# A change to a kernel

A Trainium2 kernel in Tile. Each change is traced through the code before it is run; then its result is given, and at the end why.

## The inputs

From the reference program:

~~~python
D_MODEL = 1024
BATCH = 1
SEQ = 512
DEPTH = 1
CHUNK = 64
QBLK = 128
N_MIXERS = 4
N_MEM = 256
ATT_HEADS = 16
ATT_HD = D_MODEL // ATT_HEADS
ML_HEADS = 4
ML_DK = D_MODEL // 2 // ML_HEADS
ML_DV = D_MODEL // ML_HEADS
GLA_HEADS = 4
GLA_DK = D_MODEL // 2 // GLA_HEADS
GLA_DV = D_MODEL // GLA_HEADS
GLA_RANK = 16
GLA_TAU = 16.0
XA_HEADS = 4
XA_HD = D_MODEL // XA_HEADS
D_FF = 2816
CONV_W = 3
DN_ALPHA = (2.0 * DEPTH) ** 0.25
DN_BETA = (8.0 * DEPTH) ** -0.25
LN_EPS = 1e-5
RMS_EPS = 1e-6
FOX_F_BIAS = 2.0
ML_F_BIAS = 3.0
SB_IN = 3 * D_MODEL
FOX_IN = 3 * D_MODEL + ATT_HEADS
ML_WIDTHS = [ML_HEADS * ML_DK, ML_HEADS * ML_DK, ML_HEADS * ML_DV, ML_HEADS * ML_DV, ML_HEADS, ML_HEADS]
GLA_WIDTHS = [GLA_HEADS * GLA_DK, GLA_HEADS * GLA_DK, GLA_HEADS * GLA_DV, GLA_HEADS * GLA_DV, GLA_RANK]
F32 = jnp.float32
HEAD_A = 64
N_HEADS_A = 8
C_A = N_HEADS_A * HEAD_A
R_DECAY = 64
R_ICLR = 64
R_VRES = 32
GN_EPS = HEAD_A * 1e-5
C_B = 512
C_C = 512
N_POOL_GROUPS = 4
def setup_inputs(seed=0):
    out = dict(first_inputs(seed))
    for name, value in second_inputs(seed + 1).items():
        if name != "x":
            out[name + "_2"] = value
    return out
def setup_inputs(seed=0):
    import zlib
    import numpy as np
    out = dict(_drawn_inputs(seed))
    spreads = {}
    factors = {'ffn_conv_b': 4.148,
     'rwkv_w_up_2': 28.766,
     'rwkv_a0_2': 4.333,
     'rwkv_k_k_2': 13.595,
     'rwkv_gn_b_2': 7.606,
     'rwkv_k_a_2': 2.693}
    for name, (base, spread) in spreads.items():
        noise = np.random.default_rng([zlib.crc32(name.encode()), seed]).standard_normal(out[name].shape)
        drawn = base * np.exp(spread * noise) if base else spread * noise
        out[name] = __import__('jax').numpy.asarray(drawn.astype(out[name].dtype))
    for name, factor in factors.items():
        out[name] = (out[name] * factor).astype(out[name].dtype)
    return out
~~~

## The kernel

This version passes the check below. Parts that the changes do not touch are left out, as marked.

~~~python
import math
import functools
from contextlib import ExitStack
import concourse.bass as bass
import concourse.tile as tile
from concourse import mybir
from concourse._compat import with_exitstack
from concourse.masks import make_identity
F32 = mybir.dt.float32
F32R = mybir.dt.float32r
I32 = mybir.dt.int32
AF = mybir.ActivationFunctionType
ALU = mybir.AluOpType
PSUM = bass.MemoryType.PSUM
P = 128
S = 512
D = 1024
KC = D // P
NT = S // P
M = 256
HD = 64
CH = 64
NCH = S // CH
NPAIR = 8
FF = 2816
NF = FF // P
ALPHA = 2.0 ** 0.25
LN_EPS = 1e-5
RMS_EPS = 1e-6
MAGIC = 0x5F3759DF
COLS = {}
_at = 0
for _n, _w in (("ffw0", 2 * NF), ("ffw1", 2 * NF), ("ffw2", 2 * NF), ("ffb", 2 * NF), ("mu", 17), ("w0", 4), ("a0", 4),
               ("k_k", 4), ("k_a", 4), ("r_k", 4), ("gn_w", 4), ("gn_b", 4), ("cw0", 4), ("cw1", 4), ("cw2", 4),
               ("pool_scale", 4), ("inv", 16)):
    COLS[_n] = _at
    _at += _w
C0 = float(math.exp(-0.5))
GN_EPS = 64e-5
def f32(ap):
    return ap.bitcast(F32)
class Split:
    def __init__(self, hi, lo):
        self.hi, self.lo = hi, lo
WAIT = {
    "quant": 1550, "turn1": 9, "turn2": 6, "sn0": 1, "sn1": 4, "sn2": 3, "sn3": 3, "st0": 5, "st1": 4, "st2": 5, "st3": 4,
    "gate": 4, "p1": 2, "p2": 5, "p3": 4, "p4": 3, "ac": 2, "tk": 2, "inv": 1, "invn": 2, "pw0": 4, "pw1": 4,
    "pw2": 6, "pw3": 7, "mx": 4, "ysp": 1, "gl": 1, "xc": 10, "x1": 1, "x2": 2, "x3": 2, "so": 2, "mp": 2, "pp": 1,
    "ss": 2, "us": 3, "ye": 4, "yo": 3, "yt": 1, "at0": 1, "at1": 1, "at2": 1, "at3": 1, "at4": 1,
    "at5": 2, "mh0": 2, "mh1": 3, "mh2": 1, "mh3": 2, "mh4": 1, "mix": 2, "as7": 2, "qa": 1650, "as": 1,
}
@with_exitstack
def model_kernel(ctx: ExitStack, tc: tile.TileContext, a: dict, out: bass.AP, dbg: dict):
    nc = tc.nc
    stop = dbg.get("stop")
    V, G, A, T = nc.vector, nc.gpsimd, nc.scalar, nc.tensor
    ctx.enter_context(tc.manual_schedule())
    const = ctx.enter_context(tc.tile_pool(name="const", bufs=1))
    wp = ctx.enter_context(tc.tile_pool(name="wp", bufs=1))
    big = ctx.enter_context(tc.tile_pool(name="big", bufs=1))
    sm = ctx.enter_context(tc.tile_pool(name="sm", bufs=1))
    psp = ctx.enter_context(tc.tile_pool(name="psp", bufs=1, space=PSUM))
    ALLS = slice(None)
    tok = lambda t: slice(t * P, (t + 1) * P)
    rows = lambda c: slice(32 * c, 32 * c + 32)
    hrow = lambda e: slice(HD * e, HD * e + HD)
    c3 = lambda x: x.rearrange("p (c t) -> p c t", t=CH)
    def bank(tag, name, shape=None):
        return psp.tile(shape or [P, S], F32, tag=tag, bufs={"g": 3, "a": 2, "b": 2, "c": 1}[tag], name=name)
    def bigt(name, shape, dt=F32R):
        return big.tile(shape, dt, tag="B", bufs=5, name=name)
    def big_split(name, shape):
        return Split(bigt(name + "h", shape), bigt(name + "l", shape))
    def sub(s, *idx):
        return Split(s.hi[idx], s.lo[idx])
    units = []
    spare_units = set()
    loaded, conved, taken, ringed, freed = [0], [0], [0], [0], [0]
    raws, ready, spare = {}, {}, []
    RAW, CONV = 2, 4
    raw_of = [lambda: wp.tile([P, 1024], F32, tag="wr", bufs=RAW, name="wr")]
    ahead, lo_ring = [3], [V]
    def w_load():
        i = loaded[0]
        if i >= len(units) or i >= conved[0] + RAW * len(raw_of):
            return False
        raws[i] = raw_of[i % len(raw_of)]()
        u = units[i]
        nc.sync.dma_start(raws[i] if len(u.shape) == 2 else raws[i].rearrange("p (k m) -> p k m", m=M), u)
        loaded[0] += 1
        return True
    def w_conv():
        i = conved[0]
        if i >= loaded[0]:
            return False
        if i in spare_units:
            if not spare:
                return False
            w = spare.pop(0)
            lo_of = V
        elif ringed[0] >= freed[0] + CONV:
            return False
        else:
            w = Split(wp.tile([P, 1024], F32R, tag="wh", bufs=CONV, name="wh"),
                      wp.tile([P, 1024], F32R, tag="wl", bufs=CONV, name="wl"))
            ringed[0] += 1
            lo_of = lo_ring[0]
        raw = raws.pop(i)
        A.copy(w.hi, raw)
        lo_of.tensor_tensor(w.lo, raw, f32(w.hi), ALU.subtract)
        ready[i] = w
        conved[0] += 1
        return True
    def w_take():
        i = taken[0]
        taken[0] += 1
        while i not in ready:
            w_load()
            if not w_conv():
                assert i in ready, "no room for the weights"
        return ready.pop(i)
    def w_done(n=1):
        freed[0] += n
    def pump():
        w_load()
        if conved[0] < taken[0] + ahead[0]:
            w_conv()
        w_load()
    def view(w, k, n):
        return Split(w.hi.rearrange("p (k n) -> p k n", k=k, n=n), w.lo.rearrange("p (k n) -> p k n", k=k, n=n))
    back = []
    clock = [0]
    wait = dict(WAIT, **dbg.get("wait", {}))
    quant = [wait["qa"]]
    def tick():
        for b in list(back):
            if b[1] > 0:
                b[1] -= 1
                continue
            try:
                b[1] = (next(b[0]) or 1) - 1
            except StopIteration:
                back.remove(b)
        pump()
    def drain():
        while back:
            tick()
    def until(done):
        while not done():
            tick()
    def beside(gen, wait=0):
        back.append([gen, wait])
    def together(*gens):
        left = [[g, 0] for g in gens]
        while left:
            for b in list(left):
                if b[1] > 0:
                    b[1] -= 1
                    continue
                try:
                    b[1] = (next(b[0]) or 1) - 1
                except StopIteration:
                    left.remove(b)
            if left:
                yield
    def mm(ps, l, r, start, stop):
        T.matmul(ps, l, r, start=start, stop=stop)
        clock[0] += max(r.shape[-1], 256) / 2.4
        if clock[0] >= quant[0]:
            clock[0] = 0
            return True
        return False
    def mm3(ps, pairs, start=True, stop=True, ticks=True):
        n = len(pairs)
        for z in range(3):
            for j, (l, r) in enumerate(pairs):
                due = mm(ps, (l.hi, l.hi, l.lo)[z], (r.hi, r.lo, r.hi)[z], start=start and z == 0 and j == 0,
                         stop=stop and z == 2 and j == n - 1)
                if due and ticks:
                    tick()
    def split_from(ps, hi, lo):
        A.copy(hi, ps)
        V.tensor_tensor(lo, ps, f32(hi), ALU.subtract)
    def split_to(x, hi, lo, eng=G):
        A.copy(hi, x)
        eng.tensor_tensor(lo, x, f32(hi), ALU.subtract)
        return Split(hi, lo)
    def gemm_T(ps, w, x, t0=0, t1=S):
        wv = view(w, KC, P)
        mm3(ps, [(sub(wv, ALLS, k), sub(x, ALLS, k, slice(t0, t1))) for k in range(KC)])
    def chunk(x, n=S, tag="g"):
        ps = bank(tag, "ps_chunk")
        gemm_T(ps[:, 0:n], w_take(), x, 0, n)
        w_done()
        return ps
    def chunks_by_halves(tags, x):
        pss = [bank(t, "ps_lead") for t in tags]
        ws = [w_take() for _ in tags]
        for ps, w in zip(pss, ws):
            gemm_T(ps[:, 0:256], w, x, 0, 256)
        def rest(ps, w):
            until(lambda: len(turned) == NT)
            gemm_T(ps[:, 256:S], w, x, 256, S)
            w_done()
            return ps
        return [functools.partial(rest, ps, w) for ps, w in zip(pss, ws)]
    def rsqrt(v, eps, fill=()):
        fill = list(fill)
        n = v.shape[1]
        new = lambda name: sm.tile([P, n], F32, tag=f"rs{n}", bufs=12, name=name)
        ve, nv, y, t = new("rs_v"), new("rs_n"), new("rs_y"), new("rs_t")
        V.tensor_scalar(ve, v, eps, None, ALU.add)
        V.tensor_scalar(nv, v, eps, -0.5, ALU.add, ALU.mult)
        V.tensor_scalar(y.bitcast(I32), ve.bitcast(I32), -0.5, float(MAGIC), ALU.mult, ALU.add)
        for _ in range(3):
            if n == 1:
                V.scalar_tensor_tensor(t, y, nv, y, ALU.mult, ALU.mult)
            else:
                V.tensor_tensor(t, y, y, ALU.mult)
                V.tensor_tensor(t, t, nv, ALU.mult)
            if fill:
                fill.pop(0)()
            V.scalar_tensor_tensor(y, t, 1.5, y, ALU.add, ALU.mult)
            if fill:
                fill.pop(0)()
        while fill:
            fill.pop(0)()
        return y
    def col(name, j=0, n=1):
        o = COLS[name] + j
        return colp[:, o:o + n]
    def row_param(make, src, name):
        t = make(name, [P, D])
        nc.sync.dma_start(t, src.partition_broadcast(P))
        return t
    parts = [(0, 14), (14, 22)]
    KEEP_AT = NF - 2
    POOLS = (3, 2, 1, 0)
    def rows_units(name, *steps):
        for n, cs in steps:
            for c in cs:
                if n:
                    spare_units.add(len(units))
                units.append(a[name][n, c])
    MEM_AT = 6
    for hp in range(NPAIR):
        if hp == MEM_AT:
            for u in range(2):
                spare_units.add(len(units))
                units.append(a["memT"][4 * u:4 * u + 4].rearrange("k p m -> p k m"))
        qk = [a["w_qk"][hp], a["w_qk"][NPAIR + hp]]
        v = lambda g: [a["w_v"][g, 0], a["w_v"][g, 1]]
        units += qk + v(0) if hp == 0 else qk + v((hp + 1) // 2) if hp % 2 and hp < 7 else qk
    units += [a["w_xk"][c] for c in range(8)]
    rows_units("w_o", (0, range(4)), (1, range(4)))
    units += [a["w_xv"][n, c] for n in range(2) for c in range(4)]
    units += [a["w_xq"][c] for c in range(8)]
    rows_units("w_xo", (0, range(3)), (1, range(3)), (0, [3]), (1, [3]))
    for f0, f1 in parts:
        for c in range(f0, f1):
            if c == KEEP_AT:
                rows_units("w_dn", (1, range(f0 // 2, f1 // 2)))
            units += [a["w_ff"][j] for j in (c, NF + c)]
        if f1 == NF:
            rows_units("w_dn", (0, range(f0 // 2, f1 // 2)))
        else:
            units += [a["w_dn"][n, c] for n in range(2) for c in range(f0 // 2, f1 // 2)]
    units += [a["w_in"][16]]
    units += [a["w_in"][4 * n + p] for p in (0, 1) for n in range(3)]
    units += [a["w_in"][c + i] for i in range(4) for c in (21, 25, 17, 29)]
    merge_units = lambda n: [u for d in range(0, 8, 2)
                             for u in (a["w_in"][41 + 8 * n + d], a["w_br"][n, d // 2], a["w_in"][42 + 8 * n + d])]
    units += merge_units(1)
    units += [a["w_in"][4 * n + p] for p in (2, 3) for n in range(3)]
    units += [a["w_in"][c + i] for i in POOLS for c in (33, 37)]
    units += [a["w_in"][12 + p] for p in (0, 1)]
    units += merge_units(2)
    units += [a["w_in"][12 + p] for p in (2, 3)]
    units += [a["w_in"][41 + d] for d in range(KC)] + [a["w_br"][0, d] for d in range(4)]
    rows_units("w_out", (1, range(4)), (0, range(4)))
    xT = big_split("xT", [P, KC, S])
    yT = big_split("yT", [P, NPAIR, S])
    x_raw = {}
    at_ctx = ExitStack()
    at = at_ctx.enter_context(tc.tile_pool(name="at", bufs=1))
    def att(tag, bufs, name, shape=None, dt=F32):
        return at.tile(shape or [P, S], dt, tag=tag, bufs=bufs, name=name)
    def load_x(k):
        x_raw[k] = att("w", 5, "xr")
        nc.sync.dma_start(x_raw[k], a["xT"][k])
    def conv_x(k):
        xr = x_raw.pop(k)
        A.copy(xT.hi[:, k], xr)
        V.tensor_tensor(xT.lo[:, k], xr, f32(xT.hi[:, k]), ALU.subtract)
    om = const.tile([P, 17], F32, name="om")
    oka = const.tile([P, 4], F32, name="oka")
    bd1 = const.tile([P, 2, HD], F32, name="bd1")
    bd1r = const.tile([P, 2, HD], F32R, name="bd1r")
    wup = const.tile([P, 512], F32, name="wup")
    def small_constants():
        V.tensor_scalar(om, col("mu", 0, 17), -1.0, 1.0, ALU.mult, ALU.add)
        V.tensor_scalar(oka, col("k_a", 0, 4), -1.0, 1.0, ALU.mult, ALU.add)
        nc.sync.dma_start(wup[0:64], a["w_up"])
        nc.sync.dma_start(wup[64:128], a["a_up"])
        G.memset(bd1, 0.0)
        for e in range(2):
            G.memset(bd1[hrow(e), e], 1.0)
        G.tensor_copy(bd1r, bd1)
    raw2 = [wp.tile([P, 1024], F32, tag="wr", bufs=RAW, name="wr") for _ in range(2)]
    first = [Split(wp.tile([P, 1024], F32R, tag="wh", bufs=CONV, name="wh"),
                   wp.tile([P, 1024], F32R, tag="wl", bufs=CONV, name="wl")) for _ in range(2)]
    def first_load(c, o):
        nc.sync.dma_start(raw2[c][:, o], units[c][:, o])
    def first_conv(c, o):
        A.copy(first[c].hi[:, o], raw2[c][:, o])
        V.tensor_tensor(first[c].lo[:, o], raw2[c][:, o], f32(first[c].hi[:, o]), ALU.subtract)
    FIRST = [(0, slice(0, 256)), 0, (1, slice(0, 256)), 1, (0, slice(256, 1024)), 2, (1, slice(256, 1024)), 3, 4, 5, 6, 7]
    order = [f for f in FIRST if f not in (5, 6, 7)]
    for f in order:
        load_x(f) if isinstance(f, int) else first_load(*f)
    for f in FIRST:
        if isinstance(f, int):
            conv_x(f)
            if f + 5 < KC:
                load_x(f + 5)
        else:
            first_conv(*f)
    for n in (loaded, conved, ringed):
        n[0] = 2
    ready.update(enumerate(first))
    colp = const.tile([P, a["cols"].shape[1]], F32, name="colp")
    nc.sync.dma_start(colp, a["cols"])
    ident = const.tile([P, P], F32, name="ident")
    make_identity(nc, ident)
    masks = at.tile([P, 3, S], F32, name="masks")
    G.memset(masks, 0.0)
    for m, o in [(0, 0), (0, 384), (1, 384), (2, 128), (2, 384)]:
        G.affine_select(out=masks[:, m, o:o + P], in_=masks[:, m, o:o + P], pattern=[[-1, P]],
                        compare_op=ALU.is_gt, fill=1.0, base=0, channel_multiplier=1)
    def qk_tile(name):
        return att("qk", 7, name, dt=F32R)
    k_lo = [at.tile([P, S], F32R, name=f"kl{e}") for e in range(2)]
    for e in range(2):
        A.mul(k_lo[e][hrow(1 - e)], masks[hrow(1 - e), 0], 0.0)
    def gemm_q(ps=None):
        if ps is None:
            ps = chunk(xT)
        q = [qk_tile("q") for _ in range(2)]
        for e in range(2):
            A.copy(q[e][hrow(e)], ps[hrow(e)])
        for e in range(2):
            own = hrow(e)
            V.tensor_tensor(q[e][hrow(1 - e)], ps[own], f32(q[e][own]), ALU.subtract)
        return q
    def gemm_k(ps=None):
        if ps is None:
            ps = chunk(xT)
        k = [Split(qk_tile("kh"), lo) for lo in k_lo]
        for o in range(2):
            for e in range(2):
                A.copy(k[e].hi[hrow((e + o) % 2)], ps[hrow(e)])
        for e in range(2):
            own = hrow(e)
            V.tensor_tensor(k[e].lo[own], ps[own], f32(k[e].hi[own]), ALU.subtract)
        return k
    vws = []
    def gemm_v(vs, t):
        if not vws:
            vws.extend(view(w_take(), 4, 256) for _ in range(2))
        ps = bank("g", "ps_v", [P, 2, 2, HD])
        mm3(ps.rearrange("p a b d -> p (a b d)"),
            [(sub(xT, ALLS, k, tok(t)), sub(vws[k // 4], ALLS, k % 4)) for k in range(KC)])
        if t == NT - 1:
            vws.clear()
            w_done(2)
        v = att("v", 8, "v", [P, 2, 4, HD], F32R)
        A.copy(v[:, :, 0::3, :], ps)
        V.tensor_tensor(v[:, :, 1:3, :], ps, f32(v[:, :, 0::3, :]), ALU.subtract)
        vs.append(v)
    def attention(hp, q, k, vs):
        w, wT = {}, {}
        def scores(ps, e, i, o):
            n = (i + 1) * P
            for z, part in enumerate((k[e].hi, k[e].lo)):
                T.matmul(ps[:, o:o + n], q[e][:, tok(i)], part[:, 0:n], start=z == 0, stop=z == 1)
        def weights_of(pss, m):
            keep = att("keep", 2, "keep")
            n = S // len(pss)
            for j, ps in enumerate(pss):
                A.activation(keep[:, j * n:(j + 1) * n], ps[:, 0:n], AF.Sigmoid, scale=-0.125)
            r = att("r", 2, "r")
            V.tensor_tensor_scan(r[:, ::-1], keep[:, ::-1], masks[:, m, ::-1], 1.0, ALU.mult, ALU.max)
            t = att("w", 5, "w")
            G.tensor_tensor(t[:, 0:S - 1], r[:, 1:S], r[:, 0:S - 1], ALU.subtract)
            zero = {0: t[:, 127:512:384], 1: t[:, 511:512], 2: t[:, 255:512:256]}[m]
            G.memset(zero, 0.0)
            return t
        def group(parts):
            ps = bank("b", "ps_t", [P, 4, P])
            s = Split(att("wth", 5, "wth", dt=F32R), att("wtl", 5, "wtl", dt=F32R))
            for n, (e, i, j) in enumerate(parts):
                src, o = w[e, i]
                T.transpose(ps[:, n], src[:, o + j * P:o + (j + 1) * P], ident)
                wT.setdefault((e, j), (s, n))
            split_from(ps.rearrange("p a b -> p (a b)"), s.hi, s.lo)
        pss = [bank("a", "ps_s") for _ in range(2)]
# ... lines 407 to 422 left out
        def values(e):
            ps = bank("ca"[e], "ps_o")
            for j in range(4):
                s, n = wT[e, j]
                wid = (4 - j) * P
                lhs = vs[j][:, hp % 2, 2 * e:2 * e + 2, :].rearrange("p a d -> p (a d)")
                for z, part in enumerate((s.hi, s.lo)):
                    T.matmul(ps[:, j * P:S], lhs, part[:, n * P:n * P + wid],
                             start=(j == 0 and z == 0), stop=(j == 3 and z == 1))
            own, oth = hrow(e), hrow(1 - e)
            A.copy(tmp[own], ps[oth])
            V.tensor_tensor(y[own], ps[own], tmp[own], ALU.add)
# ... lines 435 to 446 left out
        split_to(y, yT.hi[:, hp], yT.lo[:, hp])
    memT = bigt("memT", [P, 2, KC, M])
    memT = Split(memT[:, 0], memT[:, 1])
    for u in range(2):
        spare.append(Split(*[x[:, 4 * u:4 * u + 4].rearrange("p k m -> p (k m)") for x in (memT.hi, memT.lo)]))
    vs = {0: [], 1: [], 2: [], 3: []}
    for hp in range(NPAIR):
# ... lines 454 to 462 left out
        else:
            pss = [bank("g", "ps_chunk") for _ in range(2)]
            ws = [view(w_take(), KC, P) for _ in range(2)]
            for c in range(KC):
                for ps, w in zip(pss, ws):
                    mm3(ps, [(sub(w, ALLS, c), sub(xT, ALLS, c))], start=c == 0, stop=c == KC - 1)
            w_done(2)
            q, k = gemm_q(pss[0]), gemm_k(pss[1])
        if hp == 0:
# ... lines 472 to 479 left out
    small_constants()
    quant[0] = wait["quant"]
    kT = bigt("kT", [P, 2, KC, M])
    kT = Split(kT[:, 0], kT[:, 1])
    hres = bigt("hres", [P, NT, D], F32)
    for t in range(NT):
        nc.sync.dma_start(hres[:, t], a["x"][t])
    for c in range(KC):
        ps = chunk(memT, M)
        split_from(ps[:, 0:M], kT.hi[:, c], kT.lo[:, c])
    drain()
    def dump(tiles):
        for k, t in enumerate(tiles):
            nc.sync.dma_start(out[k], t)
    if stop == "y1":
# ... lines 495 to 502 left out
    def half(t, n):
        return hres[:, t, n * 512:(n + 1) * 512]
    def row_stats(t, n):
        if n == 0:
            stats[t] = sm.tile([P, 2, 6], F32, tag="bn", bufs=4, name="bn")
        V.bn_stats(stats[t][:, n], half(t, n))
    def add_residual(ps, t, n, scale=ALPHA):
        if scale is None:
            V.tensor_tensor(half(t, n), half(t, n), ps, ALU.add)
        else:
            V.scalar_tensor_tensor(half(t, n), half(t, n), scale, ps, ALU.mult, ALU.add)
    def moments(t):
        mv = sm.tile([P, 2], F32, tag="mv", bufs=4, name="mv")
        V.bn_aggr(mv, stats[t])
        return mv
    def layer_norm(pool, t, g, b):
        mv = moments(t)
        tmp = pool.tile([P, D], F32, tag="lnt", bufs=1, name="lnt")
        def centred(o):
            o = slice(o, o + 256)
            V.scalar_tensor_tensor(tmp[:, o], hres[:, t, o], mv[:, 0:1], g[:, o], ALU.subtract, ALU.mult)
        rs = rsqrt(mv[:, 1:2], LN_EPS, [functools.partial(centred, o) for o in range(0, D, 256)])
        for n in range(2):
            cs = slice(512 * n, 512 * n + 512)
            V.scalar_tensor_tensor(half(t, n), tmp[:, cs], rs, b[:, cs], ALU.mult, ALU.add)
    def to_T(src, hT, t, c, diag=None):
        ps = bank("b", "ps_hT", [P, 4, P])
        for k in range(4):
            s = src[:, (4 * c + k) * P:(4 * c + k + 1) * P]
            if diag is None:
                T.transpose(ps[:, k], s, ident)
            else:
                T.matmul(ps[:, k], s, diag, start=True, stop=True)
        d = (ALLS, slice(4 * c, 4 * c + 4), tok(t))
        split_from(ps, hT.hi[d], hT.lo[d])
    PLAN = [((0, 1), 0, 0, 8), ((0,), 1, 0, 8), ((1,), 1, 0, 8)] + [((t,), n, 0, 8) for t in (2, 3) for n in range(2)]
    PLAN2 = [((0, 1), 0, 0, 8), ((2,), 0, 0, 8)] + [((t,), 1, 0, 8) for t in range(3)] + [((3,), n, 0, 8) for n in range(2)]
    def gemm_rows(x, finish, room, plan=PLAN, kept=()):
        ws = {}
        if room:
            spare.extend(room)
            ahead[0] = 4
        else:
            ws.update(kept)
        pss = {}
        for step in plan:
            if callable(step):
                step()
                continue
            ts, n, k0, k1 = step
            for k in range(k0, k1):
                if (n, k // 2) not in ws:
                    ws[n, k // 2] = view(w_take(), 2, 512)
                for t in ts:
                    if k == 0:
                        pss[t, n] = bank("g", "ps_rows")
                    mm3(pss[t, n], [(sub(x(k), ALLS, tok(t)), sub(ws[n, k // 2], ALLS, k % 2))], start=k == 0, stop=k == 7)
                if k % 2 and n == 0 and ts[-1] == 3:
                    w_done()
            if k1 == 8:
                for t in ts:
                    finish(t, n, pss.pop((t, n)))
        ahead[0] = 3
    def run_ahead(room):
        spare.extend(room)
        ahead[0] = 8
    def kept_units():
        return {(1, k): view(w_take(), 2, 512) for k in range(4)}
    def spare_in(h, l):
        h, l = (x.rearrange("p a b -> p (a b)").rearrange("p (u n) -> p u n", n=1024) for x in (h, l))
        return [Split(h[:, i], l[:, i]) for i in range(4)]
    turned = set()
    def turn(src, hT, t, diag=None):
        for c in range(2):
            to_T(src, hT(), t, c, diag)
            if c == 0:
                yield
        turned.add(t)
    xa_ctx = ExitStack()
    xa = xa_ctx.enter_context(tc.tile_pool(name="xa", bufs=1))
    def four(name, shape, dt=F32):
        return xa.tile(shape, dt, tag="four", bufs=2, name=name)
    gb1, gb = [], []
    xa_big = lambda name: xa.tile([P, KC, S], F32R, tag="hT", bufs=2, name=name)
    hT = Split(xa_big("h1Th"), xa_big("h1Tl"))
    def finish_norm(pool, gb, hT, turn_wait):
        def finish(t, n, ps):
            add_residual(ps, t, n)
            row_stats(t, n)
            if n == 1:
                layer_norm(pool, t, *gb)
                beside(turn(hres[:, t], hT, t), wait[turn_wait])
        return finish
    def eight(name, shape):
        return xa.tile(shape, F32R, tag="eight", bufs=2, name=name)
    gemm_rows(lambda k: sub(yT, ALLS, k), finish_norm(xa, gb1, lambda: hT, "turn1"),
              spare_in(eight("wxh", [P, 8, 512]), eight("wxl", [P, 8, 512])),
              PLAN2[:2] + [lambda: gb1.extend(row_param(four, a[n][0], n) for n in ("ln_g", "ln_b"))] + PLAN2[2:])
    vm = eight("vm", [P, 2, 2, D])
    vm = Split(vm[:, 0], vm[:, 1])
    for n in range(2):
        pss = [bank(t, "ps_v2") for t in ("gg", "gc")[n]]
        for k in range(KC):
# ... lines 606 to 609 left out
            if k % 2:
                w_done()
        for m in range(2):
            d = (ALLS, m, slice(n * 512, (n + 1) * 512))
# ... lines 614 to 620 left out
    def memory_head(h):
        pT = Split(four("pTh", [P, 2, S], F32R), four("pTl", [P, 2, S], F32R))
        prs = []
        for t0 in (0, 2):
# ... lines 625 to 628 left out
            mx, nm, sums, ri = (sm.tile([P, 2], F32, tag=n, bufs=4, name=n) for n in ("mx", "nm", "sums", "ri"))
            V.reduce_max(mx, ps, mybir.AxisListType.X)
            V.tensor_scalar(nm, mx, -1.0 / 16, None, ALU.mult)
            e = xa.tile([P, 2, M], F32, tag="e", bufs=2, name="e")
# ... lines 633 to 635 left out
            for u in range(2):
                V.tensor_scalar(e[:, u], e[:, u], ri[:, u:u + 1], None, ALU.mult)
            prs.append(e)
            yield wait[f"mh{t0 // 2}"]
        for t0, pr in zip((0, 2), prs):
            ps = bank("b", "ps_pT", [P, 2, 2, P])
            for u in range(2):
# ... lines 643 to 647 left out
        for c in range(2):
# ... lines 649 to 652 left out
            attended.add(2 * h + c)
    for i, t in enumerate((bigt("oT0", [P, 4, 2, S]), eight("oT1", [P, 4, 2, S]))):
        for c in range(4):
            oT[4 * i + c] = Split(t[:, c, 0], t[:, c, 1])
    def in_turn(gens, n):
        for i in range(n):
            while len(gens) == i:
                yield
            yield from gens[i]
            yield wait["mh4"]
    heads = []
    until(lambda: len(turned) == NT)
    turned.clear()
    for c in range(KC):
        ps = chunk(hT)
        split_from(ps, qT.hi[:, c], qT.lo[:, c])
        if c % 2:
            heads.append(memory_head(c // 2))
            if c == 1:
                beside(in_turn(heads, 4))
    def after_heads():
        drain()
        gb.extend(row_param(four, a[n][1], n) for n in ("ln_g", "ln_b"))
    room = spare_in(xa_big("wxh"), xa_big("wxl"))
    h2 = {}
    def h2T():
        if not h2:
            h2["t"] = big_split("h2T", [P, KC, S])
        return h2["t"]
    def oT_of(k):
        until(lambda: k in attended)
        return oT[k]
    gemm_rows(oT_of, finish_norm(xa, gb, h2T, "turn2"), room,
              [((0, 1), 0, 0, 6), ((0,), 1, 0, 6), after_heads, ((0, 1), 0, 6, 8), ((0,), 1, 6, 8)] + PLAN[2:])
    hT = h2T()
    if stop == "h2":
        dump([hres[:, t] for t in range(NT)])
        xa_ctx.close()
        return
    xa_ctx.close()
    ff_ctx = ExitStack()
    ff = ff_ctx.enter_context(tc.tile_pool(name="ff", bufs=1))
    ff_row = lambda n, s: ff.tile(s, F32, name=n)
    ln_g, ln_b = (row_param(ff_row, a[n][2], n) for n in ("ln_g", "ln_b"))
    pre = row_param(ff_row, a["pre_w"][0], "pre")
    dram = ctx.enter_context(tc.tile_pool(name="dram", bufs=1, space=bass.MemoryType.DRAM))
    x2 = dram.tile([NT, P, D], F32, name="x2")
    h3 = {}
    def h3T():
        if not h3:
            h3["t"] = big_split("h3T", [P, KC, S])
        return h3["t"]
    gv = {}
    gv_big = {}
    def conv(j, ps):
        cw = lambda r: col(f"ffw{r}", j)
        c = ff.tile([P, S], F32, tag="c", bufs=6, name="c")
        A.activation(c, ps, AF.Identity, scale=cw(2), bias=col("ffb", j))
        for r in (1, 0):
            V.scalar_tensor_tensor(c[:, 2 - r:S], ps[:, 0:S - 2 + r], cw(r), c[:, 2 - r:S], ALU.mult, ALU.add)
        return c
    def gated(f, cg, cv):
        end = f == NF - 1
        A.activation(cg, cg, AF.Gelu_apprx_tanh)
        (V if end else G).tensor_tensor(cv, cg, cv, ALU.mult)
        yield wait["gl" if end else "gate"]
        if f < 8:
            if f % 4 == 0:
                gv_big[f // 4] = bigt("gvb", [P, 4, 2, S])
            g = gv_big[f // 4][:, f % 4]
        else:
            g = ff.tile([P, 2, S], F32R, tag="gv", bufs=8, name="gv")
        gv[f] = split_to(cv, g[:, 0], g[:, 1], V if end else G)
    until(lambda: {0, 1} <= turned)
    lead = chunks_by_halves("ggga", hT)
    for pi, (f0, f1) in enumerate(parts):
        if pi:
            run_ahead(spare_in(bigt("wxh", [P, 8, 512]), bigt("wxl", [P, 8, 512])))
        for f in range(f0, f1):
            if f == KEEP_AT:
                kept = kept_units()
            cs = []
            for isv in range(2):
                ps = lead.pop(0)() if lead else chunk(hT)
                cs.append(conv(f + NF * isv, ps))
            beside(gated(f, *cs))
        last = pi == 1
        def gated_of(f):
            until(lambda: f in gv)
            return gv[f]
        def finish_down(t, n, ps):
            add_residual(ps, t, n, None if last else ALPHA)
            if last:
                row_stats(t, n)
                if n == 1:
                    layer_norm(ff, t, ln_g, ln_b)
                    if stop != "x2":
                        beside(second_in(t, *second_norm(t)), wait[f"sn{t}"])
        def second_norm(t):
            nc.sync.dma_start(x2[t], hres[:, t])
            ms = sm.tile([P, 2], F32, tag="ms2", bufs=4, name="ms")
            hp = ff.tile([P, D], F32, tag="hp", bufs=2, name="hp")
            for n in range(2):
                cs = slice(512 * n, 512 * n + 512)
                sq = ff.tile([P, 512], F32, tag="sq", bufs=2, name="sq")
                A.activation(sq, half(t, n), AF.Square, accum_out=ms[:, n:n + 1])
                G.tensor_tensor(hp[:, cs], half(t, n), pre[:, cs], ALU.mult)
            return ms, hp
        def second_in(t, ms, hp):
            ms2 = sm.tile([P, 1], F32, tag="ms", bufs=4, name="ms2")
            V.tensor_scalar(ms2, ms[:, 0:1], ms[:, 1:2], 1.0 / D, ALU.add, ALU.mult)
            nx = rsqrt(ms2, RMS_EPS)
            diag = None
            if t < NT - 1:
                A.mul(hp, hp, nx)
            else:
                diag = ff.tile([P, P], F32, tag="diag", bufs=1, name="diag")
                V.tensor_scalar(diag, ident, nx, None, ALU.mult)
            yield wait[f"st{t}"]
            yield from turn(hp, h3T, t, diag)
        if last:
            turned.clear()
            gemm_rows(lambda k: gated_of(f0 + k), finish_down, (), kept=kept)
        else:
            for n in range(2):
                pss = [bank(t, "ps_d") for t in ("aabb" if n == 0 else "gggc")]
                for f in range(f0, f1):
                    if (f - f0) % 2 == 0:
                        w = view(w_take(), 2, 512)
                    for t in range(NT):
                        mm3(pss[t], [(sub(gated_of(f), ALLS, tok(t)), sub(w, ALLS, (f - f0) % 2))], start=f == f0, stop=f == f1 - 1)
                    if (f - f0) % 2:
                        w_done()
                for t in range(NT):
                    finish_down(t, n, pss[t])
    if stop == "x2":
        dump([hres[:, t] for t in range(NT)])
        ff_ctx.close()
        return
    until(lambda: {0, 1} <= turned)
    hT = h3T()
    lead = chunks_by_halves("ggga", hT)
    until(lambda: len(turned) == NT)
    drain()
    ff_ctx.close()
    b2 = ctx.enter_context(tc.tile_pool(name="b2", bufs=1))
    def slot(name, shape=None, dt=F32):
        return b2.tile(shape or [P, S], dt, tag="p", bufs=20, name=name)
    def temp(name, shape=None, dt=F32):
        return b2.tile(shape or [P, S], dt, tag="e", bufs=6, name=name)
    def double(name):
        return b2.tile([P, NT, 4, CH], F32, tag="d", bufs=2, name=name)
    def quad(name, shape, dt=F32):
        return b2.tile(shape, dt, tag="q4", bufs=3, name=name)
    reset = b2.tile([P, NCH, CH], F32, name="reset")
    G.memset(reset, 1.0)
    G.memset(reset[:, :, 0:1], 0.0)
    tri = b2.tile([P, 2, CH], F32, name="tri")
    id64 = b2.tile([P, CH], F32, name="id64")
    G.memset(tri, 1.0)
    for e in range(2):
        for z in range(2):
            v = tri[hrow(e), z]
            G.affine_select(out=v, in_=v, pattern=[[1, CH]], compare_op=ALU.is_gt if z == 0 else ALU.is_ge,
                            fill=0.0, base=0, channel_multiplier=-1)
        G.tensor_copy(id64[hrow(e)], ident[hrow(e), hrow(e)])
    def proj_in():
        return lead.pop(0)() if lead else chunk(hT)
    def shifted(j, name, make):
        ps = proj_in()
        s = make(name)
        A.activation(s, ps, AF.Identity, scale=om[:, j:j + 1])
        V.scalar_tensor_tensor(s[:, 1:S], ps[:, 0:S - 1], col("mu", j), s[:, 1:S], ALU.mult, ALU.add)
        return s
    def silu(x, name, ps=False, make=temp):
        sg = make(name + "_s")
        A.activation(sg, x, AF.Sigmoid)
        (V if ps else G).tensor_tensor(sg, x, sg, ALU.mult)
        return sg
    NB2 = 2
    misc = bigt("misc", [P, 16, 2, P], F32)
    ar = misc[:, 0:8].rearrange("p (q z h) e d -> p q z (h e d)", q=2, z=2)
    vu = misc[:, 8:16]
    wa = b2.tile([P, S], F32, name="wa")
    pc = b2.tile([P, NB2, NCH, 1], F32, name="pc")
    rkv, bvs, keep = {}, {}, {}
    ycur, zss, ysplit, normed = {}, {}, set(), set()
    kr = lambda h: slice(CH * h, CH * h + CH)
    ur = lambda h: slice(CH * (1 - h), CH * (1 - h) + CH)
    sts = ar[:, :, 0].rearrange("p q (g d) -> p q g d", d=CH)
    def rwkv_pair(p, ab, abd, a21):
        r, k, v = rkv.pop(p)
        q = p % NB2
        sg, ai = slot("sg"), slot("ai")
        for z, (o, b) in enumerate(((sg, "w0"), (ai, "a0"))):
            ps = bank("b", "ps_wa")
            T.matmul(ps, wup[hrow(z), tok(p)], wa[hrow(z)], start=True, stop=True)
            A.activation(o, ps, AF.Sigmoid, bias=col(b, p))
        sq = slot("sq")
        A.activation(sq, k, AF.Square, scale=col("k_k", p))
        cs = slot("cs")
        V.tensor_tensor_scan(cs, reset.rearrange("p c t -> p (c t)"), sg, 0.0, ALU.mult, ALU.add)
        yield wait["p1"]
        ps = bank("b", "ps_ss")
        for t in range(NT):
            T.matmul(ps[:, 2 * t:2 * t + 2], sq[:, tok(t)], bd1[:, :, 0], start=True, stop=True)
        ss = sm.tile([P, 8], F32, tag="ss", bufs=2, name="ss")
        V.tensor_scalar(ss, ps[:, 0:8], 1e-24, None, ALU.max)
        ri = rsqrt(ss, 0.0)
        rb = slot("rb", [P, 8, HD])
        A.copy(rb, ri.unsqueeze(2).to_broadcast([P, 8, HD]))
        km = slot("km")
        A.activation(km, ai, AF.Identity, scale=col("k_a", p), bias=oka[:, p:p + 1])
        G.tensor_tensor(km, k, km, ALU.mult)
        dec = b2.tile([P, NCH, CH + 1], F32, tag="dec", bufs=1, name="dec")
# ... lines 868 to 872 left out
        ps = bank("b", "ps_ri")
# ... lines 874 to 884 left out
        ps = bank("b", "ps_rk")
# ... lines 886 to 901 left out
        def tokens(src):
            ps = bank("b", "ps_tok", [P, 4, P])
            for t in range(NT):
                T.transpose(ps[:, t], src[:, tok(t)], ident)
            return ps
        ps = tokens(v)
# ... lines 908 to 933 left out
        for h in range(2):
            ps = tokens(kbh.rearrange("p t z i -> p (t z i)")[:, 512 * h:512 * h + 512])
            kbt.append(slot("kbt", [P, 4, P]))
            A.copy(kbt[h], ps)
            yield wait["tk"]
        ps = bank("c", "ps_av", [P, NT, 2, CH])
# ... lines 940 to 947 left out
    def rwkv_steps(b):
        pairs = (2 * b, 2 * b + 1)
        ab = quad("ab", [64, 32, 32])
        abd = dram.tile([NB2, 2, NT, 2, 2, 32, 32], F32, name=f"abd{b}")
        xtd = dram.tile([NB2, 2, NT, 4, 32, 32], F32, name=f"xtd{b}")
        a21 = slot("a21", [P, NB2, 8, 32])
        def prepared(p):
            while p not in rkv:
                yield
            if p % 2:
                yield wait["pp"]
            yield from rwkv_pair(p, ab, abd, a21)
# ... lines 960 to 965 left out
        for j in range(31):
            n = 31 - j
            tm = b2.tile([64, 256], F32, tag="tm", bufs=1, name="tm")[:, 0:(j + 1) * n].rearrange("p (c i) -> p c i", i=n)
# ... lines 969 to 984 left out
        def blocks(l, r, of, to):
            ps = bank("b", "ps_x", [P, 16, 32])
            for n in range(16):
                for h in range(2):
                    T.matmul(ps[rows(2 * h + to), n], l[rows(2 * h + of), n], r[rows(2 * h + of), n], start=True, stop=True)
            return ps
        ps = blocks(a21.rearrange("p q n i -> p (q n) i"), xn, 0, 1)
# ... lines 992 to 994 left out
        ps = blocks(t1, xc[:, :, 32:64], 1, 0)
# ... lines 996 to 999 left out
        def chunk_solve(p):
            at_, av = keep[p][:2]
            q = p % NB2
            pss = [bank("a", "ps_w", [P, NT, 2, CH]) for _ in range(2)]
            for z, x in enumerate((at_, av)):
                for t in range(NT):
                    for e in range(2):
# ... lines 1007 to 1032 left out
        def chunk_adds(p):
            kbt = keep[p][2]
            q = p % NB2
            ps = bank("c", "ps_n", [P, NCH, CH])
            for g in range(NCH - 1):
                for e in range(2):
                    T.matmul(ps[hrow(e), g], kbt[g // 4][:, g % 4, hrow(e)], vu[:, g, q, hrow(e)],
                             start=g == 0, stop=g == NCH - 2)
            A.copy(sts[:, q, 0:NCH - 1], ps[:, 0:NCH - 1])
# ... lines 1042 to 1048 left out
        for g in range(1, NCH - 1):
            ps = bank("c", "ps_st", [P, NB2, CH])
            for q, p in enumerate(pairs):
                for e in range(2):
                    T.matmul(ps[hrow(e), q], mt[p][hrow(e), g], sts[hrow(e), q, g - 1], start=q == 0, stop=q == 1)
# ... lines 1054 to 1062 left out
        for g in range(NCH):
            t, h = divmod(g, 2)
            for q, p in enumerate(pairs):
                for e in range(2):
                    T.matmul(ys[e][kr(h), q, t], keep[p][3][e][:, g], vu[:, g, q, hrow(e)],
                             start=False, stop=g >= NCH - 2 and q == 1)
        yt = vu.rearrange("p g q d -> p (g q d)")[:, 0:1024].rearrange("p (q t e d) -> p q t e d", q=2, t=NT, e=2)
        mv = sm.tile([P, 2, 2, NT, 2], F32, tag="gmv", bufs=2, name="gmv")
        for e in range(2):
            for q in range(2):
                for t in range(NT):
                    bs = sm.tile([P, 6], F32, tag="gbs", bufs=4, name="gbs")
# ... lines 1075 to 1079 left out
        va = sm.tile([P, 2, 2, NT], F32, tag="gva", bufs=2, name="gva")
# ... lines 1081 to 1085 left out
        yield wait["ye"]
        for q, p in enumerate(pairs):
            ps = bank("b", "ps_yT")
            for t in range(NT):
# ... lines 1090 to 1095 left out
    def new_y(name):
        ysplit.clear()
        ycur["t"] = bigt(name, [P, 2, 4, S])
    def y_split(i, x):
        yield wait["ysp"]
        split_to(x, ycur["t"][:, 0, i], ycur["t"][:, 1, i])
        ysplit.add(i)
    def rwkv_out(p):
        while p not in zss:
            yield
        o = temp("yo")
        V.scalar_tensor_tensor(o, bvs[p], col("gn_b", p), zss.pop(p), ALU.add, ALU.mult)
        yield wait["yo"]
        ya[p] = split_to(o, slot("yah", dt=F32R), slot("yal", dt=F32R))
    def short_conv(i):
        ps = proj_in()
        cu = temp("cu")
        A.copy(cu, ps)
        ps = proj_in()
# ... lines 1115 to 1119 left out
        ps = proj_in()
# ... lines 1121 to 1124 left out
    def pool(i, pw):
        x = temp("pu")
        A.copy(x, proj_in())
        pooled = {}
        beside(pool_window(i, x, pooled))
        zs = silu(proj_in(), "pz", ps=True)
        beside(pool_mix(i, pw, pooled, zs), wait["mix"])
# ... lines 1132 to 1145 left out
    def pool_mix(i, pw, pooled, zs):
        while not pooled:
            yield
        yield wait["mx"]
        ps = bank("b", "ps_mix")
        mm3(ps, [(sub(pw, ALLS, i), pooled["h"])], ticks=False)
        V.scalar_tensor_tensor(zs, ps, col("pool_scale", i), zs, ALU.mult, ALU.mult)
        yield from y_split(i, zs)
    def gate(g):
        A.activation(g, proj_in(), AF.Sigmoid)
        return g
    def merge(n):
        if "t" not in mT:
            mT["t"] = bigt("merged", [P, KC, S], F32)
        merged = mT["t"]
        y = [sub(Split(ycur["t"][:, 0], ycur["t"][:, 1]), ALLS, i) for i in range(4)] if n else ya
        for d in range(KC):
            g = gate(temp("gate")) if n else gates[:, d]
            if d % 2 == 0:
                w = w_take()
            wv = Split(*[x.rearrange("p (c k n) -> p c k n", c=2, k=4) for x in (w.hi, w.lo)])
            if n:
                until(lambda: len(ysplit) == 4)
            ps = bank("g", "ps_br")
            mm3(ps, [(sub(wv, ALLS, d % 2, k), y[k]) for k in range(4)])
            if d % 2:
                w_done()
            if n == 1:
                V.tensor_tensor(merged[:, d], ps, g, ALU.mult)
# ... lines 1175 to 1184 left out
    ps = proj_in()
    A.activation(wa, ps, AF.Identity, scale=om[:, 16:17])
    V.scalar_tensor_tensor(wa[:, 1:S], ps[:, 0:S - 1], col("mu", 16), wa[:, 1:S], ALU.mult, ALU.add)
    A.activation(wa[0:64], wa[0:64], AF.Tanh)
    def rwkv_all():
        for b in range(2):
            yield from rwkv_steps(b)
    def rwkv_in(b):
        for p in (2 * b, 2 * b + 1):
            rkv[p] = tuple(shifted(4 * n + p, "rkv"[n], slot) for n in range(3))
# ... lines 1195 to 1208 left out
    for p in range(4):
# ... lines 1210 to 1213 left out
        if p < 2:
            until(lambda: p in normed)
            beside(rwkv_out(p), 2)
    gates = bigt("gates", [P, KC, S], F32)
    for d in range(KC):
        gate(gates[:, d])
# ... lines 1220 to 1227 left out
    def fin(d):
        m = mT["t"][:, d]
        mg[d] = Split(mgh[:, d], slot("mgl", dt=F32R))
        A.copy(mg[d].hi, m)
        V.tensor_tensor(mg[d].lo, m, f32(mg[d].hi), ALU.subtract)
    post = quad("post", [P, D])
    nc.sync.dma_start(post, a["post_w"][0].partition_broadcast(P))
    run_ahead(spare_in(bigt("wxh", [P, 8, 512]), bigt("wxl", [P, 8, 512])))
    raw_of.append(lambda: quad("wr", [P, 1024]))
    mgh = bigt("mgh", [P, KC, S])
    merge(0)
    xr, oh = {}, {}
    def load_xr():
        for t in range(NT):
            xr[t] = [slot("xr") for _ in range(2)]
            for z in range(2):
                nc.sync.dma_start(xr[t][z], x2[t][:, 512 * z:512 * z + 512])
    def finish_out(t, n, ps):
        cs = slice(512 * n, 512 * n + 512)
        if n == 0:
            stats[t] = sm.tile([P, 2, 6], F32, tag="bn", bufs=4, name="bn")
        V.bn_stats(stats[t][:, n], ps)
        if n == 1:
            mv = moments(t)
            ms = sm.tile([P, 1], F32, tag="ms", bufs=4, name="ms")
            V.scalar_tensor_tensor(ms, mv[:, 0:1], mv[:, 0:1], mv[:, 1:2], ALU.mult, ALU.add)
        o = oh[t, n] = temp("oh")
        def scaled(z):
            z = slice(z, z + 512 // (1 + n))
            V.tensor_tensor(o[:, z], ps[:, z], post[:, cs][:, z], ALU.mult)
        if n == 0:
            scaled(0)
            return
        rs = rsqrt(ms, RMS_EPS, [functools.partial(scaled, z) for z in (0, 256)])
        for z in (1, 0):
            cs = slice(512 * z, 512 * z + 512)
# ... lines 1264 to 1267 left out
def pack(inputs):
# ... lines 1269 to 1271 left out
    def cols(w):
        k, n = w.shape
        return w.reshape(k // P, P, n // P, P).transpose(2, 1, 0, 3).reshape(n // P, P, k)
    def rows(w, n, kc):
        k, m = w.shape
        return w.reshape(k // (P * kc), kc, P, m // n, n).transpose(3, 0, 2, 1, 4).reshape(m // n, k // (P * kc), P, kc * n)
    def tok(x):
        return x.T.reshape(x.shape[1] // P, P, x.shape[0])
# ... lines 1280 to 1299 left out
    r["cols"] = np.concatenate([v.reshape(-1, P).T for v in vecs] + [inv], axis=1)
    r["w_in"] = cols(s("w_in"))
    wb = s("w_branch")
    r["w_br"] = np.stack([cols(wb[n]).reshape(4, 2, P, 512).transpose(0, 2, 1, 3).reshape(4, P, 1024) for n in range(3)])
# ... lines 1304 to 1311 left out
def build(nc, arrays, out_shape, dbg):
    args = {n: nc.dram_tensor(f"in_{n}_dram", v.shape, mybir.dt.from_np(v.dtype), kind="ExternalInput").ap()
            for n, v in arrays.items()}
    out = nc.dram_tensor("out_0_dram", out_shape, F32, kind="ExternalOutput").ap()
    with tile.TileContext(nc) as tc:
        model_kernel(tc, args, out, dbg)
def kernel(**inputs):
    import concourse.bacc as _bacc
    from concourse.bass_utils import run_bass_kernel_spmd as _run
    nc = _bacc.Bacc("TRN2", target_bir_lowering=False, num_devices=1)
    arrays = pack(inputs)
    build(nc, arrays, (1, S, D), {})
    r = _run(nc, [{f"in_{n}_dram": v for n, v in arrays.items()}], core_ids=[0])
    return r.results[0]["out_0_dram"]
~~~

## The check

Each version is built for the chip and then run in the instruction-level simulator with its race detector on. The run must end, and the outputs must be finite and agree with the reference within bounds. A version can fail by a data race, a semaphore race, a deadlock, NaN or inf, wrong values, a read of memory that it has not written, or a refusal by the build. The simulator fills memory that was never written with NaN and refuses most reads of bytes that still belong to an earlier tile. Tile gives a tile its slot at its first write; tiles of one tag take their slots in the order in which the code first writes them, while other ready work may be reordered; a deadlock over slots is found when the kernel is built. The race detector takes semaphore waits and drains, with what follows from them, as order. Queue order serves between TensorE's matmuls and transposes, except in the row-tile case below; on another engine it does not order a compute instruction's write after an earlier compute instruction's read, whatever the distance. It also counts as data races, when nothing orders them, two engines on one PSUM bank and 32-partition quadrant, reads included; two matmuls from different row tiles of one tiling mode into one bank and quadrant; and two Pool instructions in which different Q7 cores both read or both write the same 16 partitions, the cores being counted from each operand's start partition. A wait on an engine's compute instruction covers its earlier compute instructions. Most reads of SBUF or PSUM bytes last written under another tensor's name are refused, padding included.

## Change 1, to the kernel above

~~~diff
--- before.py
+++ after.py
@@ -43,7 +43,7 @@
     def __init__(self, hi, lo):
         self.hi, self.lo = hi, lo
 WAIT = {
-    "quant": 1550, "turn1": 9, "turn2": 6, "sn0": 1, "sn1": 4, "sn2": 3, "sn3": 3, "st0": 5, "st1": 4, "st2": 5, "st3": 4,
+    "quant": 1550, "turn1": 6, "turn2": 6, "sn0": 1, "sn1": 4, "sn2": 5, "sn3": 3, "st0": 5, "st1": 4, "st2": 5, "st3": 4,
     "gate": 4, "p1": 2, "p2": 5, "p3": 4, "p4": 3, "ac": 2, "tk": 2, "inv": 1, "invn": 2, "pw0": 4, "pw1": 4,
     "pw2": 6, "pw3": 7, "mx": 4, "ysp": 1, "gl": 1, "xc": 10, "x1": 1, "x2": 2, "x3": 2, "so": 2, "mp": 2, "pp": 1,
     "ss": 2, "us": 3, "ye": 4, "yo": 3, "yt": 1, "at0": 1, "at1": 1, "at2": 1, "at3": 1, "at4": 1,
@@ -193,17 +193,18 @@
         gemm_T(ps[:, 0:n], w_take(), x, 0, n)
         w_done()
         return ps
-    def chunks_by_halves(tags, x):
+    def chunks_by_halves(tags, x, spares=0):
         pss = [bank(t, "ps_lead") for t in tags]
         ws = [w_take() for _ in tags]
         for ps, w in zip(pss, ws):
             gemm_T(ps[:, 0:256], w, x, 0, 256)
-        def rest(ps, w):
+        def rest(ps, w, ring):
             until(lambda: len(turned) == NT)
             gemm_T(ps[:, 256:S], w, x, 256, S)
-            w_done()
+            if ring:
+                w_done()
             return ps
-        return [functools.partial(rest, ps, w) for ps, w in zip(pss, ws)]
+        return [functools.partial(rest, ps, w, i >= spares) for i, (ps, w) in enumerate(zip(pss, ws))]
     def rsqrt(v, eps, fill=()):
         fill = list(fill)
         n = v.shape[1]
@@ -265,8 +266,9 @@
             rows_units("w_dn", (0, range(f0 // 2, f1 // 2)))
         else:
             units += [a["w_dn"][n, c] for n in range(2) for c in range(f0 // 2, f1 // 2)]
-    units += [a["w_in"][16]]
-    units += [a["w_in"][4 * n + p] for p in (0, 1) for n in range(3)]
+    rows_of_in = [a["w_in"][16]] + [a["w_in"][4 * n + p] for p in (0, 1) for n in range(3)]
+    spare_units.update(range(len(units), len(units) + 1))
+    units += rows_of_in
     units += [a["w_in"][c + i] for i in range(4) for c in (21, 25, 17, 29)]
     merge_units = lambda n: [u for d in range(0, 8, 2)
                              for u in (a["w_in"][41 + 8 * n + d], a["w_br"][n, d // 2], a["w_in"][42 + 8 * n + d])]
@@ -754,7 +756,7 @@
             hp = ff.tile([P, D], F32, tag="hp", bufs=2, name="hp")
             for n in range(2):
                 cs = slice(512 * n, 512 * n + 512)
-                sq = ff.tile([P, 512], F32, tag="sq", bufs=2, name="sq")
+                sq = ff.tile([P, 512], F32, tag="sq", bufs=1, name="sq")
                 A.activation(sq, half(t, n), AF.Square, accum_out=ms[:, n:n + 1])
                 G.tensor_tensor(hp[:, cs], half(t, n), pre[:, cs], ALU.mult)
             return ms, hp
@@ -772,6 +774,8 @@
             yield from turn(hp, h3T, t, diag)
         if last:
             turned.clear()
+            lead_w = ff.tile([P, 2, 1024], F32R, name="lead_w")
+            spare.append(Split(lead_w[:, 0], lead_w[:, 1]))
             gemm_rows(lambda k: gated_of(f0 + k), finish_down, (), kept=kept)
         else:
             for n in range(2):
@@ -791,7 +795,7 @@
         return
     until(lambda: {0, 1} <= turned)
     hT = h3T()
-    lead = chunks_by_halves("ggga", hT)
+    lead = chunks_by_halves("gggaa", hT, 1)
     until(lambda: len(turned) == NT)
     drain()
     ff_ctx.close()
~~~

### Trace

1. The hunks, in order.
   - `WAIT`: "turn1" 9 to 6 and "sn2" 3 to 5. These are tick counts for `beside` generators.
   - `chunks_by_halves`: a new `spares` argument. The first `spares` entries skip `w_done()`, which touches only the `freed` counter.
   - Units: `w_in[16]` joins `spare_units`. The order of the list is unchanged.
   - `sq` (pool ff): bufs 2 to 1.
   - Before the last `gemm_rows`: new ff tile `lead_w` [P, 2, 1024] F32R, pushed to `spare` as hi/lo halves.
   - Lead call: tags "ggga" become "gggaa", with `spares` 1. Five PSUM banks and five units are taken.

2. Waits. "turn1" feeds `beside(turn(hres[:, t], hT, t), ...)` after `layer_norm`. The generator is created after the instructions that write `hres[:, t]` have been emitted, so an earlier start still reads normalised rows through tracked dependencies. Consumers stand behind `until(lambda: len(turned) == NT)`. "sn2" delays `second_in(2, ...)`. Its `ms`, `hp` tiles are allocated in `second_norm` at call time, and hp has 2 buffers. Does the delay let t=3's hp need t=1's slot too early? The allocation for t=3 happens in `finish_down(3, 1)`. In PLAN, t=2 n=1 is followed by the t=3 n=0 and n=1 steps, each 24 matmuls of N=512 at 213 ns, about 5.1 us a step, or roughly 3.3 ticks at 1550. By then t=1, released one two-step group earlier (sn1 4, st1 4, then turn), has had about 13 ticks and needs 4+4+2. t=2's own hp sits in the other slot. Closed.

3. Is the spare handed to the right unit? `spare.pop(0)` serves units in list order. `run_ahead` at pi=1 adds 4 spares, and `rows_units("w_dn", (1, range(7, 11)))` holds 4 spare units. `kept_units()` takes all four at f=20, so those four spares are gone before `lead_w` is appended. The n=0 w_dn units have `if n:` false and use the ring. The next spare unit is then `w_in[16]`. If `w_conv` reaches it early, `if not spare: return False` holds it without an error. `w_take` for it comes only in `chunks_by_halves`, after the append. Correct.

4. Ring count. In the last `gemm_rows`, the four n=0 units are ringed, and freed in step ((3,), 0) by `if k % 2 and n == 0 and ts[-1] == 3`. So freed equals the count ringed before the leads. The leads are unit 0 in `lead_w` and units 1 to 4 in the ring: four slots with CONV = 4. The fourth passes, as freed+3 < freed+4. Unit 5 returns False until a `rest` frees. `rest` 0 has ring False (0 >= 1), and `rest` 1 to 4 call `w_done()` once each, so ringed and freed balance. Does `proj_in` after the leads stall? Four frees have happened by then. No.

5. Order of leads. Units are 16, then 4n+p for p=0 (n=0,1,2), then p=1 n=0. `lead.pop(0)` serves wa, r0, k0, v0, r1, matching `rwkv_in(0)`.

6. Banks. "g" has 3 and "a" has 2, so "gggaa" fills both. `to_T` in the pending turns uses "b", so `until` and `drain` can finish. The second halves write columns 256:512 with start set. By the Trainium skill's PSUM page, `first_mm` clears bits over the bank and not the data, and the first-half group is complete, so its values survive. The second "a" bank is held until r1 is evacuated. `chunk_solve` needs both "a" banks, but follows both pairs' preparation, and `prepared` waits on `while p not in rkv`, so r1 has been consumed. During `rest` 4 there are 24 matmuls of 107 ns, about 2.6 us, hence one or two ticks. Pair 0 can start then, but its printed opening uses "b" and yields `wait["p1"]` = 2. Some of its later lines are left out. Printed ones use "b" and "c".

7. `sq` with one buffer. `A.activation(sq, ..., AF.Square, accum_out=...)` is its only accessor, always ScalarE. Reuse is a write after write on one engine, with Tile's release between. No reader, no cycle.

8. Operands. `A.copy(w.hi, raw)` and the VectorE subtract write the F32R halves, as the ring units do. `view` rearranges [P, 1024] to k=8, n=128. The whole of both halves is written before the matmul reads. Legal.

9. Space, per partition while ff is open. const: 96+32+512+512+2048+1024+512 = 4736. wp: (2+4+4)*4096 = 40960. big: 5*16384 = 81920. ff: three rows 12288, lnt 4096, c 12288, gv 32768, hp 8192, sq 2048, diag 512, lead_w 8192, together 80384. sm is about 3300. The sum is about 211300 of about 212800 bytes. As a cross-check, b2's printed tags (40960+12288+8192+12288+2048+512+256+2048+64+2080+1024 = 81760) exceed ff on the same base, and that version builds. It fits, closely.

10. Lifetime of `lead_w`. `ff_ctx.close()` follows `drain()`, but `rest` 0 is a partial called at the first `proj_in()`, after b2 opens. Its 24 matmuls over columns 256:512 read `lead_w` after the pool closes. Are the bytes overwritten first? Between them in code stand `G.memset(reset, ...)`, `tri` and `id64` writes, all on GpSimd, into b2 space that overlays ff. Tile makes a tile's release depend on all its accessors, and these matmuls are accessors. So a b2 tile overlaying `lead_w` has to wait for them.

11. Does that wait form a cycle? `rest` 0 needs `hT` (big, complete after `drain`), `lead_w` and its bank. On the PE queue nothing before it needs a b2 tile. On ScalarE and VectorE the first b2 writes are to `wa`, after `rest` 0. The pump's conversions in between use wp tiles and V. Only GpSimd would be held, and nothing that `rest` 0 needs remains on GpSimd. So a memset waiting for the matmuls is satisfiable. Whether the builder accepts an access after the pool's close is its own behaviour, which the Trainium skill does not say. That remains the open risk.

12. Weighing. Counters, unit order, banks, space and operands close. The riskiest new access is the read of `lead_w` by `rest` 0 after `ff_ctx.close()`. It closes on the release depending on every accessor, with only the GpSimd `G.memset(reset, 1.0)` group ahead of it and no cycle. If that failed it would be as a deadlock, a data race or a read of another tile's bytes. The forecast is a pass, with moderate confidence.

Verdict before the run: it passes the check (chance of passing: 66 in 100).

### Result

The version passed the check.

## Why change 1 passed

A near version deadlocked:

~~~text
DeadlockException: Deadlock detected!
Tile h3Tl_6627 (needed by I-6634, InstTensorTensor from kernel.py::183) is waiting for a slot of tag 'B' of pool 'big' (bufs=5); all of that tag's slots are held by h3Th_6626, hres_2126, wl2_6386, wxh_5773, wxl_5774.
If the tiles on a line above must be live at the same time, raise bufs= for their tag or give some of them another tag.
  line 1327, in kernel: build(nc, arrays, (1, S, D), {})
  line 1320, in build: with tile.TileContext(nc) as tc:
~~~

From that version to this one:

~~~diff
--- before.py
+++ after.py
@@ -44,5 +44,5 @@
         self.hi, self.lo = hi, lo
 WAIT = {
-    "quant": 1550, "turn1": 6, "turn2": 6, "sn0": 1, "sn1": 4, "sn2": 3, "sn3": 3, "st0": 5, "st1": 4, "st2": 5, "st3": 4,
+    "quant": 1550, "turn1": 6, "turn2": 6, "sn0": 1, "sn1": 4, "sn2": 5, "sn3": 3, "st0": 5, "st1": 4, "st2": 5, "st3": 4,
     "gate": 4, "p1": 2, "p2": 5, "p3": 4, "p4": 3, "ac": 2, "tk": 2, "inv": 1, "invn": 2, "pw0": 4, "pw1": 4,
     "pw2": 6, "pw3": 7, "mx": 4, "ysp": 1, "gl": 1, "xc": 10, "x1": 1, "x2": 2, "x3": 2, "so": 2, "mp": 2, "pp": 1,
@@ -268,5 +268,5 @@
             units += [a["w_dn"][n, c] for n in range(2) for c in range(f0 // 2, f1 // 2)]
     rows_of_in = [a["w_in"][16]] + [a["w_in"][4 * n + p] for p in (0, 1) for n in range(3)]
-    spare_units.update(range(len(units), len(units) + 2))
+    spare_units.update(range(len(units), len(units) + 1))
     units += rows_of_in
     units += [a["w_in"][c + i] for i in range(4) for c in (21, 25, 17, 29)]
@@ -757,5 +757,5 @@
             for n in range(2):
                 cs = slice(512 * n, 512 * n + 512)
-                sq = ff.tile([P, 512], F32, tag="sq", bufs=2, name="sq")
+                sq = ff.tile([P, 512], F32, tag="sq", bufs=1, name="sq")
                 A.activation(sq, half(t, n), AF.Square, accum_out=ms[:, n:n + 1])
                 G.tensor_tensor(hp[:, cs], half(t, n), pre[:, cs], ALU.mult)
@@ -775,6 +775,6 @@
         if last:
             turned.clear()
-            lead_w = bigt("wl2", [P, 2, 2, 1024])
-            spare.extend(Split(lead_w[:, u, 0], lead_w[:, u, 1]) for u in range(2))
+            lead_w = ff.tile([P, 2, 1024], F32R, name="lead_w")
+            spare.append(Split(lead_w[:, 0], lead_w[:, 1]))
             gemm_rows(lambda k: gated_of(f0 + k), finish_down, (), kept=kept)
         else:
@@ -796,5 +796,5 @@
     until(lambda: {0, 1} <= turned)
     hT = h3T()
-    lead = chunks_by_halves("gggaac", hT, 2)
+    lead = chunks_by_halves("gggaa", hT, 1)
     until(lambda: len(turned) == NT)
     drain()
~~~

The fragile place is tag "B" of pool `big`, `bufs=5`. While the last `gemm_rows` runs, `hres`, `wxh` and `wxl` are live: the kept `w_dn` weights for n=1 sit in `wxh` and `wxl` and are still read in the step for t=3. The turns of t=0 onward then write `h3Th` and `h3Tl`. That is five tiles for five slots. `h2T` and both `gvb` tiles have had their last reads by then.

The near version put the lead weights in the same tag: `lead_w = bigt("wl2", [P, 2, 2, 1024])`. Its message lists `h3Th`, `hres`, `wl2`, `wxh`, `wxl` as holders and `h3Tl` as the waiter, six tiles for five slots. None can leave. The waiting `InstTensorTensor` is the VectorE subtract that writes `lo` in `split_from`; VectorE's later residual additions and t=1's `rsqrt` stand behind it, and t=1's transposes, which need that `rsqrt`, come on TensorE ahead of the n=1 matmuls for t=3. `wl2` itself is read only by the lead chunks, later still.

Here `lead_w = ff.tile([P, 2, 1024], F32R, name="lead_w")` takes 8192 bytes of ff and no B slot. The rule, from the code's `bufs=5` and the message: a tag's simultaneously live tiles may not exceed its slots. The build ended in the near version, so nothing reached a chip.

The trace in hindsight. The forecast was right, but no step counted the live tiles of tag "B", the place where the near version broke; step 9 only sums its bytes, "5*16384". The pass rests in the trace on steps 3, 4, 10 and 11.

Step 2: "roughly 3.3 ticks" is false. Each matmul adds 512/2.4 = 213.3 and the clock resets at 1550, so a tick falls every 8 matmuls: 24 give 3. "about 13 ticks" is therefore 12 over four steps; t=1's turn ends at tick 10, so the closing holds.

Step 9's sums recount correctly, apart from sm, which was estimated. Step 6 leaned partly on left-out lines of `rwkv_pair`. The doubt of step 11, a read of `lead_w` after `ff_ctx.close()`, is settled for the builder and simulator; chip not run.

To carry over. When a change adds a long-lived tile, count the tiles of its tag that are live together at the fullest moment against `bufs`, not only the pool's bytes; if they must be live at the same time, a tag already full needs a raised `bufs=`, where the bytes allow it, or the tile elsewhere.
